# A change to a kernel

A Trainium2 kernel in raw Bass. Each change is traced through the code before it is run; then its result is given, and at the end why.

## The inputs

From the reference program:

~~~python
D_MODEL = 1024
BATCH = 1
SEQ = 1024
DEPTH = 2
DEC_BATCH = 8
DEC_SEQ = 1
PAST_LEN = 4096
PAGE_SIZE = 128
N_META = 16
N_A_LAYERS = DEPTH // 2
N_B_LAYERS = DEPTH - N_A_LAYERS
POOL_WINDOWS = (2, 4, 8, 16)
N_POOL_GROUPS = len(POOL_WINDOWS)
POOL_GROUP = D_MODEL // N_POOL_GROUPS
POOL_HIST = max(POOL_WINDOWS) - 1
N_HEADS = 8
QK_NOPE = 128
QK_ROPE = 64
V_HEAD = 128
Q_LORA = 384
KV_LORA = 256
ROPE_THETA = 10000.0
D_FF = -(-8 * D_MODEL // (3 * 256)) * 256
ALPHA = (2 * DEPTH) ** 0.25
BETA = (8 * DEPTH) ** -0.25
Q_BLOCK = 128
LN_EPS = 1e-5
RMS_EPS = 1e-6
SM_SCALE = (QK_NOPE + QK_ROPE) ** -0.5
kernel_name = "yoco_pool_mla_decoder_step"
_drawn_inputs = setup_inputs
def setup_inputs(seed: int = 0) -> dict:
    key = jax.random.key(seed)
    ks = jax.random.split(key, 24)
    n_pages = PAST_LEN // PAGE_SIZE
    n_used = DEC_BATCH * n_pages
    n_pool_pages = n_used + n_used // 4
    def nrm(k, shape, scale):
        return jax.random.normal(k, shape, jnp.float32) * scale
    page_table = jax.random.permutation(ks[5], n_pool_pages)[:n_used].reshape(DEC_BATCH, n_pages).astype(jnp.int32)
    return {
        'x_prompt': nrm(ks[0], (BATCH, SEQ, D_MODEL), 1.0),
        'x_sample': nrm(ks[1], (DEC_BATCH, DEC_SEQ, D_MODEL), 1.0),
        'state_pool': nrm(ks[2], (N_A_LAYERS, DEC_BATCH, POOL_HIST, D_MODEL), 1.0),
        'cache_ckv': nrm(ks[3], (n_pool_pages, PAGE_SIZE, KV_LORA), 1.0),
        'cache_kpe': nrm(ks[4], (n_pool_pages, PAGE_SIZE, QK_ROPE), 1.0),
        'page_table': page_table,
        'meta_tokens': nrm(ks[6], (N_META, D_MODEL), 1.0),
        'ln_g': 1.0 + nrm(ks[7], (DEPTH, 2, D_MODEL), 0.01),
        'ln_b': nrm(ks[8], (DEPTH, 2, D_MODEL), 0.01),
        'pool_w': nrm(ks[9], (N_A_LAYERS, N_POOL_GROUPS, POOL_GROUP, POOL_GROUP), POOL_GROUP ** -0.5 * BETA),
        'pool_scale': 1.0 + nrm(ks[10], (N_A_LAYERS, D_MODEL), 0.1),
        'w_gate': nrm(ks[11], (DEPTH, D_MODEL, D_FF), D_MODEL ** -0.5),
        'w_up': nrm(ks[12], (DEPTH, D_MODEL, D_FF), D_MODEL ** -0.5),
        'w_down': nrm(ks[13], (DEPTH, D_FF, D_MODEL), D_FF ** -0.5 * BETA),
        'wq_a': nrm(ks[14], (N_B_LAYERS, D_MODEL, Q_LORA), D_MODEL ** -0.5),
        'q_norm': 1.0 + nrm(ks[15], (N_B_LAYERS, Q_LORA), 0.01),
        'wq_b': nrm(ks[16], (N_B_LAYERS, Q_LORA, N_HEADS * (QK_NOPE + QK_ROPE)), Q_LORA ** -0.5),
        'wo': nrm(ks[17], (N_B_LAYERS, N_HEADS * V_HEAD, D_MODEL), (N_HEADS * V_HEAD) ** -0.5 * BETA),
        'wkv_a': nrm(ks[18], (D_MODEL, KV_LORA + QK_ROPE), D_MODEL ** -0.5),
        'kv_norm': 1.0 + nrm(ks[19], (KV_LORA,), 0.01),
        'wkv_b': nrm(ks[20], (KV_LORA, N_HEADS, QK_NOPE + V_HEAD), KV_LORA ** -0.5),
    }
def setup_inputs(seed=0):
    import zlib
    import numpy as np
    out = dict(_drawn_inputs(seed))
    spreads = {}
    factors = {'cache_ckv': 5.899,
     'cache_kpe': 8.0,
     'ln_g': 2.744,
     'ln_b': 2.685,
     'q_norm': 8.0,
     'kv_norm': 5.781}
    for name, (base, spread) in spreads.items():
        noise = np.random.default_rng([zlib.crc32(name.encode()), seed]).standard_normal(out[name].shape)
        drawn = base * np.exp(spread * noise) if base else spread * noise
        out[name] = __import__('jax').numpy.asarray(drawn.astype(out[name].dtype))
    for name, factor in factors.items():
        out[name] = (out[name] * factor).astype(out[name].dtype)
    return out
~~~

## The kernel

This version passes the check below. Parts that the changes do not touch are left out, as marked.

~~~python
from contextlib import ExitStack
import numpy as np
import concourse.bass as bass
from concourse import mybir
from concourse.alu_op_type import AluOpType as ALU
F32 = mybir.dt.float32
F32R = mybir.dt.float32r
I32 = mybir.dt.int32
ACT = mybir.ActivationFunctionType
AX = mybir.AxisListType
P = 128
BANK = 512
LO = 64
# ... lines 14 to 25 left out
        self.at, n = {}, 0
# ... lines 27 to 36 left out
def kept_constants(n_heads, n_samples, past, half, scale):
# ... lines 38 to 44 left out
    rows = np.arange(64)
# ... lines 46 to 61 left out
    nt = ns + nm
# ... lines 63 to 85 left out
    tiles = seq // P
# ... lines 87 to 93 left out
def rope_columns(seq, nm, half, scale):
    cos, sin = rope_angles(nm + np.arange(seq), half)
# ... lines 96 to 98 left out
PARTS = 3
class Sems:
    STAGES = ("mix", "ffn0", "att", "ffn1")
    def __init__(self, ctx, nc, tiles, steps):
        self.ctx, self.nc, self.made = ctx, nc, {}
        rows = tiles + 1
# ... lines 105 to 111 stand in the diff
        ffn.update({n: 2 * (PARTS + 1) * steps for n in ("h_hi", "h_lo")})
        self.totals = {"mix": every, "ffn0": ffn, "att": every, "ffn1": ffn}
# ... lines 114 to 117 left out
        before = self.STAGES[:self.STAGES.index(stage)]
# ... lines 119 to 124 left out
    def at(self, name, n):
        return self[name], self.shared(name)[1] + n
class Chain:
    def __init__(self, eng, sem, base=0):
        self.eng, self.sem, self.base, self.n = eng, sem, base, 0
    def link(self, ins):
        ins.then_inc(self.sem, 1)
        self.n += 1
        self.eng.wait_ge(self.sem, self.base + self.n)
# ... lines 134 to 142 left out
def product(pe, out, still, moving, start, stop):
    pe.matmul(out, still[0], moving[0], start=start, stop=False)
    pe.matmul(out, still[0], moving[1], start=False, stop=False)
    return pe.matmul(out, still[1], moving[0], start=False, stop=stop)
def product_tail(pe, out, still, moving, start, stop):
    pe.matmul(out, still, moving[0], start=start, stop=False)
    return pe.matmul(out, still, moving[1], start=False, stop=stop)
# ... lines 150 to 166 left out
def unit_bank(u):
    return UNIT_BANKS[u % 3]
def pe_unit_free(pe, k, ph, u):
    if not isinstance(u, int) or u >= 3:
        pe.wait_ge(*k.s.at(ph + "_unit_taken", u - 2))
def dve_add_unit(dve, k, ph, u, t, e, nt, scaled, chain):
# ... lines 173 to 175 left out
    ps = k.ps[:, unit_bank(2 * t + e), :]
    def add(part):
        if scaled:
            return dve.scalar_tensor_tensor(out=row, in0=row, scalar=ALPHA, in1=part, op0=ALU.mult, op1=ALU.add)
        return dve.tensor_tensor(row, row, part, ALU.add)
    if t < k.tiles:
        add(ps).then_inc(s[ph + "_unit_taken"], 1)
        return
    chain.link(add(ps[0:nt]))
    dve.tensor_tensor(row, row, ps[LO:LO + nt], ALU.add).then_inc(s[ph + "_unit_taken"], 1)
# ... lines 186 to 189 left out
    st = k.stats[:, t % 2]
# ... lines 191 to 207 left out
def dve_row_scale(dve, k, ph, t, nt, chain):
# ... lines 209 to 213 left out
    dve.tensor_scalar(k.shift[0:n, col], k.mean_var[0:n, t, 0:1], k.scale[0:n, col], -1.0,
                      ALU.mult, ALU.mult).then_inc(k.s[ph + "_scale"], 1)
# ... lines 216 to 221 left out
def pool_gain_bias(pool, k, ph, t, nt):
# ... lines 223 to 227 left out
    pool.tensor_tensor(row, row, k.gain[0:n, :], ALU.mult).then_inc(k.s[ph + "_gained"], 1)
    pool.wait_ge(*k.s.at(ph + "_gained", t + 1))
    pool.tensor_tensor(row, row, k.bias[0:n, :], ALU.add).then_inc(k.s[ph + "_rows"], 1)
def sp_load_gain(sp, k, ph, layer, which):
    sp.dma_start(k.gain[:, :], k.ln_g[layer, which, :].partition_broadcast(P)).then_inc(k.s[ph + "_gain_in"], 16)
    sp.dma_start(k.bias[:, :], k.ln_b[layer, which, :].partition_broadcast(P)).then_inc(k.s[ph + "_gain_in"], 16)
# ... lines 234 to 277 left out
def pe_norm_stage(pe, k, ph, nt, units, turn, between=None):
    for step in range(k.tiles + 4):
        if step <= k.tiles:
            units(step)
        if between is not None:
            between(step)
        if turn and 3 <= step:
            pe_turn(pe, k, ph, step - 3, nt)
def act_norm_stage(act, k, ph, nt, turn, extra=None):
    for step in range(k.tiles + 4):
# ... lines 288 to 295 left out
def dve_norm_stage(dve, k, ph, nt, turn, scaled, unit0=0, extra=None):
    chain = Chain(dve, *k.s.at(ph + "_norm_steps", 0))
    for step in range(k.tiles + 5):
        if turn and 4 <= step:
            dve_turned_lo(dve, k, ph, step - 4, nt)
        if extra is not None:
            extra(step)
        if step <= k.tiles:
            t = step
            for e in range(2):
                dve_add_unit(dve, k, ph, unit0 + 2 * t + e, t, e, nt, scaled, chain)
            dve_row_stats(dve, k, ph, t, nt, chain, unit0 + 2 * t + 2)
        if 1 <= step <= k.tiles + 1:
            dve_row_scale(dve, k, ph, step - 1, nt, chain)
# ... lines 310 to 312 left out
def mixer_sp(sp, k):
    s = k.s
    nt = k.ns + k.nm
# ... lines 316 to 331 left out
    sp.dma_start(k.pool_prompt[0, 0], k.x_prompt[0, k.seq - 15:k.seq, :]).then_inc(s["stored"], 16)
# ... lines 333 to 353 left out
def mixer_pe(pe, k):
    s, nt = k.s, k.ns + k.nm
# ... lines 356 to 358 left out
    def pool_half(t, half):
# ... lines 360 to 366 left out
        for j in range(4):
            kc = 4 * half + j
# ... lines 369 to 381 left out
    def unit(t, e):
# ... lines 383 to 387 left out
        for g in (2 * e, 2 * e + 1):
            cols = slice((g % 2) * 256, (g % 2 + 1) * 256)
            for h in range(2):
                kc = 2 * g + h
# ... lines 392 to 408 left out
    nt = k.ns + k.nm
# ... lines 410 to 433 left out
def mixer_dve(dve, k):
# ... lines 435 to 453 left out
    dve_norm_stage(dve, k, "mix", k.ns + k.nm, True, True, extra=extra)
# ... lines 455 to 459 left out
    pool_norm_stage(pool, k, "mix", k.ns + k.nm)
class Ffn:
# ... lines 462 to 467 stand in the diff
    def s(self, name):
        return self.k.s[self.name(name)]
    def part(self, p):
        width = -(-(self.k.seq + self.nt) // (2 * PARTS)) * 2
        return p * width, min((p + 1) * width, self.k.seq + self.nt)
    def pieces(self, p):
        a, b = self.part(p)
        if b <= self.k.seq:
            return [(0, 0, b - a, a)]
        return [(0, 0, self.k.seq - a, a), (1, self.k.seq - a, b - a, 0)]
    def h_view(self, par, part, slot, piece):
        where, a, b, at = piece
        if where == 0:
            return self.k.h[:, par, part, slot, at:at + b - a]
        return self.k.h_tail[:, par, slot, part * LO:part * LO + b - a]
    def h_count(self, q):
        chunk, r = q // PARTS, q % PARTS
        return (PARTS + 1) * chunk + r + 1 + (r == PARTS - 1)
    def steps_of(self, eng, body, last):
        body(0, 0)
        with eng.Fori(0, (self.steps - 3) // 2) as j:
            body(2 * j + 1, 1)
            body(2 * j + 2, 0)
        for st in range(self.steps - 2, self.steps):
            body(st, st % 2)
        last()
    def raw(self, i):
        return self.k.raw[:, i % 3, :]
    def wgu(self, st, c_slot, m, part):
# ... lines 497 to 503 left out
    def sp(self, sp):
        k = self.k
        def tile(st, i, src):
# ... lines 507 to 511 left out
            if not (isinstance(st, int) and 6 * st + i < 3):
                sp.wait_ge(*self.k.s.at(self.name("w_lo"), 6 * st + i - 2))
# ... lines 514 to 518 left out
        def down(c, i):
            return self.raw(i), k.w_down[self.layer][bass.ts(c, P), :]
        def body(st, par):
            if isinstance(st, int) and st == 0:
                plan = [("g", 0), ("g", 1), ("g", 2)]
            elif isinstance(st, int) and st == self.steps - 1:
# ... lines 525 to 527 left out
            for n, (kind, c) in enumerate(plan):
                for m in range(2):
                    i = 2 * n + m
                    tile(st, i, gate_up(c, m, i) if kind == "g" else down(c + m, i))
        self.steps_of(sp, body, lambda: sp_load_gain(sp, k, self.ph, self.layer, 1))
    def latent_products(self, pe):
        def between(step):
            if step >= self.k.tiles + 2:
# ... lines 536 to 543 stand in the diff
            eng.wait_ge(*self.k.s.at(self.name("raw_in%d" % (i % 3)), 16 * (2 * st + i // 3 + 1)))
            hi_part(eng, hi, self.raw(i)).then_inc(self.s("w_hi"), 1)
        else:
            eng.wait_ge(*self.k.s.at(self.name("w_hi"), 6 * st + i + 1))
            lo_part(eng, lo, self.raw(i), hi).then_inc(self.s("w_lo"), 1)
    def split_gate_up(self, eng, st, i, c, slot, act):
        if act and not (isinstance(c, int) and c < 2):
            eng.wait_ge(*self.k.s.at(self.name("gu_done"), PARTS * c - PARTS))
# ... lines 552 to 557 stand in the diff
        for m in range(2):
            self.split_tile(eng, st, i + m, self.k.wd[:, 0, m, :], self.k.wd[:, 1, m, :], act)
    def weights(self, eng, st, chunk_slot, act):
        first = isinstance(st, int) and st == 0
        last = isinstance(st, int) and st == self.steps - 1
        if chunk_slot == 0:
            if first:
                self.split_gate_up(eng, 0, 2, 1, 1, act)
            else:
                self.split_gate_up(eng, st, 0, 2 * st + 1, 1, act)
# ... lines 568 to 573 stand in the diff
        g = PARTS * slot + p
        if isinstance(st, int) and st == 0 and slot == 0:
            pe.wait_ge(*k.s.at(self.x_ph + "_turned_lo", (2 * k.tiles - 2, 2 * k.tiles, 2 * k.tiles + 1)[p]))
        if p == 0:
            ready = (2 + 2 * slot) if isinstance(st, int) and st == 0 else 6 * st + 2 * slot
            pe.wait_ge(*self.k.s.at(self.name("w_lo"), ready))
        if not (isinstance(st, int) and st == 0 and g < 2):
            pe.wait_ge(*self.k.s.at(self.name("h_mul"), 2 * PARTS * st + g - 1))
        a, b = self.part(p)
        for m in range(2):
            for kc in range(k.kc):
                mm = product(pe, ps[:, 2 * (g % 2) + m, 0:b - a],
                             (self.wgu(st, slot, m, 0)[:, kc, :], self.wgu(st, slot, m, 1)[:, kc, :]),
                             (k.xt_hi[:, kc, a:b], k.xt_lo[:, kc, a:b]), kc == 0, kc == k.kc - 1)
        mm.then_inc(self.s("gu_done"), 1)
    def first_product(self, pe, p):
        self.gate_up(pe, 0, 0, p)
    def pe(self, pe):
        k, nt, ps = self.k, self.nt, self.k.ps
# ... lines 593 to 600 stand in the diff
                out = ps[:, unit_bank(2 * t + e), :]
                cols = slice(e * BANK, (e + 1) * BANK)
                for c in range(2):
                    w = (k.wd[:, 0, c, cols], k.wd[:, 1, c, cols])
                    if t < k.tiles:
                        rows = slice(t * P, (t + 1) * P)
                        mm = product(pe, out, (k.h[:, par, 0, c, rows], k.h[:, par, 1, c, rows]), w, c == 0, c == 1)
# ... lines 608 to 624 stand in the diff
        def silu(st, slot, p):
            g = PARTS * slot + p
            n = 2 * PARTS * st + g
            a, b = self.part(p)
            act.wait_ge(*self.k.s.at(self.name("gu_done"), n + 1))
            if not (isinstance(n, int) and n < 2):
                act.wait_ge(*self.k.s.at(self.name("h_mul"), n - 1))
            act.activation(k.silu[:, g % 2, 0:b - a], k.ps[:, 2 * (g % 2), 0:b - a], ACT.Silu).then_inc(self.s("silu"), 1)
        def hidden_hi(st, slot, p, par):
            g = PARTS * slot + p
            act.wait_ge(*self.k.s.at(self.name("h_mul"), 2 * PARTS * st + g + 1))
            if not (isinstance(st, int) and st < 2) and slot == 0 and p == 0:
                act.wait_ge(*self.k.s.at(self.name("unit_done"), 18 * (st - 1)))
            for piece in self.pieces(p):
                hi_part(act, self.h_view(par, 0, slot, piece), k.hidden[:, g % 2, piece[1]:piece[2]])\
                    .then_inc(self.s("h_hi"), 1)
        def body(st, par):
            if self.layer == 1 and isinstance(st, int) and st == 0:
                act.wait_ge(*k.s.at("att_unit_done", 2 * (k.tiles + 1)))
            for slot in range(2):
                self.weights(act, st, slot, True)
                for p in range(PARTS):
                    silu(st, slot, p)
                    hidden_hi(st, slot, p, par)
            if isinstance(st, int) and st == 0:
                for t in range(k.tiles + 1):
                    row = rows_of(k, t, nt)
# ... lines 652 to 658 stand in the diff
        k, nt = self.k, self.nt
        def mul(st, slot, p):
            g = PARTS * slot + p
            n = 2 * PARTS * st + g
            a, b = self.part(p)
            dve.wait_ge(*self.k.s.at(self.name("silu"), n + 1))
            if not (isinstance(n, int) and n < 2):
                dve.wait_ge(*self.k.s.at(self.name("h_lo"), 2 * (PARTS + 1) * st + self.h_count(g - 2)))
            dve.tensor_tensor(k.hidden[:, g % 2, 0:b - a], k.silu[:, g % 2, 0:b - a], k.ps[:, 2 * (g % 2) + 1, 0:b - a],
                              ALU.mult).then_inc(self.s("h_mul"), 1)
        def hidden_lo(st, slot, p, par):
            g = PARTS * slot + p
            dve.wait_ge(*self.k.s.at(self.name("h_hi"), 2 * (PARTS + 1) * st + self.h_count(g)))
            for piece in self.pieces(p):
                lo_part(dve, self.h_view(par, 1, slot, piece), k.hidden[:, g % 2, piece[1]:piece[2]],
                        self.h_view(par, 0, slot, piece)).then_inc(self.s("h_lo"), 1)
        def body(st, par):
            for slot in range(2):
                self.weights(dve, st, slot, False)
# ... lines 678 to 684 stand in the diff
                dve.wait_ge(*self.k.s.at(self.name("x_scaled"), k.tiles + 1))
            for t in range(k.tiles + 1):
# ... lines 687 to 694 stand in the diff
        pool_norm_stage(pool, self.k, self.ph, self.nt)
def results_sp(sp, k):
# ... lines 697 to 708 left out
def latent_width(k, u):
    return k.kv_w if u <= k.tiles else k.q_w
def latent_sp(sp, k):
    s = k.s
    sp.wait_ge(*s.at("ffn0_w_lo", 6 * k.ffn[0].steps))
    for n in range(2 * 4):
        if n >= 4:
            sp.wait_ge(s["lat_w_lo"], n - 3)
        w, width = (k.wkv_a, k.kv_w) if n < 4 else (k.wq_a[0], k.q_w)
        sp.dma_start(k.lat_raw(n), w.rearrange("(c p) e -> p c e", p=P)[:, 2 * (n % 4):2 * (n % 4) + 2, :])\
          .then_inc(s["lat_raw_in%d" % (n % 4)], 16)
        if n == 3:
            sp.wait_ge(*s.at("ffn0_rows", k.tiles + 1))
            sp.dma_start(k.rope_rows[:, :, :], k.in_rope_rows.rearrange("p (t c) -> p t c", t=k.tiles + 1))\
              .then_inc(s["lat_tables_in"], 16)
            sp.dma_start(k.kv_gain[:, :], k.kv_norm.partition_broadcast(P)).then_inc(s["lat_tables_in"], 16)
            sp.dma_start(k.q_gain[:, :], k.q_norm[0, :].partition_broadcast(P)).then_inc(s["lat_tables_in"], 16)
    sp.dma_start(k.x_spill.rearrange("(t p) d -> p t d", p=P), k.x_main[:, :, :]).then_inc(s["spilled"], 16)
    for t in range(k.tiles + 1):
        sp.wait_ge(s["lat_ready"], t + 1)
        row = k.lat_row[:, t % 3, :]
        if t < k.tiles:
            at = slice(k.nm + t * P, k.nm + (t + 1) * P)
# ... lines 732 to 741 left out
def latent_split(eng, k, n, act):
    s = k.s
    hi, lo = k.lat_w(n)
# ... lines 745 to 751 stand in the diff
    else:
        eng.wait_ge(s["lat_w_hi"], n + 1)
        lo_part(eng, lo, k.lat_raw(n), hi).then_inc(s["lat_w_lo"], 1)
def latent_unit(pe, k, u):
# ... lines 756 to 762 stand in the diff
    if u < half:
        pe.wait_ge(*s.at("ffn0_turned_lo", min(2 * t + 2, 2 * k.tiles + 1)))
    pe_unit_free(pe, k, "lat", u)
    bank = unit_bank(u)
    for kc in range(k.kc):
        hi, lo = k.lat_w(4 * (u // half) + kc // 2)
        wt = (hi[:, kc % 2, :], lo[:, kc % 2, :])
        if t < k.tiles:
            rows = slice(t * P, (t + 1) * P)
            mm = product(pe, k.ps[:, bank, 0:w], (k.xt_hi[:, kc, rows], k.xt_lo[:, kc, rows]), wt,
                         kc == 0, kc == k.kc - 1)
        else:
            mm = product_tail(pe, k.ps[0:LO + nt, bank, 0:w], k.xt_tail[:, kc, 0:LO + nt], wt,
                              kc == 0, kc == k.kc - 1)
    mm.then_inc(s["lat_unit_done"], 1)
def latent_pe(pe, k):
    s, nt = k.s, k.ns + k.nm
# ... lines 780 to 790 left out
    for step in range(2, latent_tasks(k) + 3):
# ... lines 792 to 795 left out
def latent_parts(k, u):
    half, nt = k.tiles + 1, k.ns + k.nm
    t, b0 = u % half, LAT_BLOCKS * (u // half)
    n = P if t < k.tiles else nt
    ps = k.ps[:, u % 4, 0:LAT_BLOCKS * n].rearrange("p (b n) -> p b n", b=LAT_BLOCKS)
    blocks = slice(b0, b0 + LAT_BLOCKS)
    if t < k.tiles:
        cols = slice(k.nm + t * P, k.nm + (t + 1) * P)
        return ps, k.lat[:, 0, blocks, cols], k.lat[:, 1, blocks, cols], None
    return ps[:, :, k.ns:nt], k.lat[:, 0, blocks, 0:k.nm], k.lat[:, 1, blocks, 0:k.nm], (ps[:, :, 0:k.ns], k.lat_s[:, blocks, :])
def latent_act(act, k):
    s, nt, half = k.s, k.ns + k.nm, k.tiles + 1
# ... lines 808 to 814 stand in the diff
            rms = k.rank if u < half else k.q_w
            act.wait_ge(s["lat_unit_taken"], u + 1)
# ... lines 817 to 821 left out
            act.activation(k.lat_row[0:n, u % 3, 0:rms], k.lat_in[0:n, u % 2, 0:rms], ACT.Square,
                           accum_out=k.lat_ss[0:n, u:u + 1]).then_inc(s["lat_square"], 1)
# ... lines 824 to 831 stand in the diff
            src, hi, lo, sample = latent_parts(k, v)
            if v == 0:
                act.wait_ge(s["lat_pads"], 2)
            hi_part(act, hi, src).then_inc(s["lat_hi"], 1)
def latent_dve(dve, k):
    s, nt, half = k.s, k.ns + k.nm, k.tiles + 1
    chain = Chain(dve, s["lat_steps"])
    def take(u):
        t, w = u % half, latent_width(k, u)
        dve.wait_ge(s["lat_unit_done"], u + 1)
        ps = k.ps[:, unit_bank(u), 0:w]
# ... lines 843 to 850 left out
    def finish(u):
# ... lines 852 to 869 left out
        ins = dve.tensor_tensor(out[:, r:r + 2 * h], x[:, r:r + 2 * h], table[:, 0:2 * h], ALU.mult)
        dve.tensor_tensor(k.rope_tmp[0:n, 0:h], x[:, r + h:r + 2 * h], table[:, 2 * h:3 * h], ALU.mult)
        chain.link(dve.tensor_tensor(k.rope_tmp[0:n, h:2 * h], x[:, r:r + h], table[:, 3 * h:4 * h], ALU.mult))
        chain.link(dve.tensor_tensor(out[:, r:r + 2 * h], out[:, r:r + 2 * h], k.rope_tmp[0:n, 0:2 * h], ALU.add))
        dve.tensor_copy(out[:, r + 2 * h:r + 4 * h], out[:, r:r + 2 * h]).then_inc(s["lat_ready"], 1)
    def lo(u):
        dve.wait_ge(s["lat_hi"], u + 1)
        src, hi, lo, sample = latent_parts(k, u)
        if sample is not None:
            dve.tensor_copy(sample[1], sample[0])
# ... lines 880 to 897 stand in the diff
def values_slot(h):
    return h % 3
# ... lines 900 to 988 left out
def split_own(eng, k, h, act):
    s = k.s
    for n, (raw, parts) in enumerate(((k.wn_raw(h), k.wn), (k.wk_raw(h), k.wk))):
        if act:
            if n == 0:
                eng.wait_ge(*s.at("lat_raw_in%d" % (h % 2), 32 + 32 * (h // 2 + 1)))
                if h:
                    last = max(v for u, v in k.unit_no.items() if u[0] in ("qn", "kn") and u[1] == h - 1)
                    eng.wait_ge(s["hd_unit_done"], last + 1)
# ... lines 998 to 1030 left out
        cols = slice(t * BANK, (t + 1) * BANK)
        return k.ps[:, bank, :], k.qn[:, h % 2, 0, cols], k.qn[:, h % 2, 1, cols]
    w = k.keys // 3
    cols = slice(t * w, (t + 1) * w)
# ... lines 1035 to 1045 left out
def heads_pe(pe, k):
# ... lines 1047 to 1131 left out
    def new_scores():
        pe.wait_ge(s["sq_taken"], 6 * (k.heads // 2))
        for b in range(k.ns):
            for m in range(3):
                rows = slice(0, 64 if m == 2 else P)
# ... lines 1137 to 1243 left out
def heads_act(act, k):
# ... lines 1245 to 1262 left out
    def rotary_query(h):
# ... lines 1264 to 1266 left out
        for t in range(2):
            cols = slice(t * BANK, (t + 1) * BANK)
            rows = slice(64 * half, 64 * half + 64)
            act.wait_ge(s["qp_steps"], 4 * (h // 2) + 2 * t + 2)
            hi_part(act, k.qp[rows, half, cols], k.rotated[rows, t, :]).then_inc(s["qp_hi"], 1)
# ... lines 1272 to 1340 left out
    cols = slice((m % 2) * P, (m % 2 + 1) * P)
    src = k.ps[:, 5 + g % 2, place * P:(place + count) * P].rearrange("p (b n) -> p b n", b=count)
    return src, k.pt[:, 0, slot:slot + count, cols], k.pt[:, 1, slot:slot + count, cols]
def heads_dve(dve, k):
    s = k.s
    def unit(u):
        kind, h, t, bank = u
        number = k.unit_no[u[:3]]
        if kind == "qp":
# ... lines 1350 to 1355 left out
            dve.tensor_tensor(rotated, k.ps[:, bank, :], k.rope_cols[:, 0, cols], ALU.mult).then_inc(s["hd_unit_lo"], 1)
            dve.tensor_tensor(k.swapped[t], k.swapped[t], k.rope_cols[:, 1, cols], ALU.mult).then_inc(s["qp_steps"], 1)
            dve.wait_ge(s["hd_unit_lo"], number + 1)
            dve.wait_ge(s["qp_steps"], 4 * h + 2 * t + 1)
            dve.tensor_tensor(rotated, rotated, k.swapped[t], ALU.add).then_inc(s["qp_steps"], 1)
# ... lines 1361 to 1375 left out
    def rotary_query(h):
        half = h % 2
        rows, others = slice(64 * half, 64 * half + 64), slice(64 - 64 * half, 128 - 64 * half)
        for t in range(2):
            cols = slice(t * BANK, (t + 1) * BANK)
            dve.wait_ge(s["qp_hi"], 2 * h + t + 1)
            lo_part(dve, k.qp[others, half, cols], k.rotated[rows, t, :], k.qp[rows, half, cols]).then_inc(s["qp_lo"], 1)
    def sample_queries(j):
        dve.wait_ge(s["sq_copied"], 5 * j + 4)
        src = k.ps[:, 7, 256:272].rearrange("p (h b) -> p h b", h=2)
        dve.tensor_scalar(k.sq_nope, src, k.sm_scale, None, ALU.mult).then_inc(s["sq_taken"], 1)
        o = KEPT.at["rope_sample"][0]
        cos, sin = k.kept[:, o:o + 1], k.kept[:, o + 1:o + 2]
        dve.tensor_scalar(k.sq_swapped, k.sq_swapped, sin, k.sm_scale, ALU.mult, ALU.mult).then_inc(s["sq_steps"], 1)
        dve.tensor_scalar(k.sq_rotated, k.ps[:, 7, 272:280], cos, k.sm_scale, ALU.mult, ALU.mult).then_inc(s["sq_steps"], 1)
        dve.wait_ge(s["sq_steps"], 3 * j + 2)
        dve.tensor_tensor(k.sq_rotated, k.sq_rotated, k.sq_swapped, ALU.add).then_inc(s["sq_steps"], 1)
# ... lines 1393 to 1399 left out
    def row_max(m):
# ... lines 1401 to 1406 left out
        last = k.ps[:, b0 + pieces - 1, w - masked:w]
        dve.tensor_tensor(last, last, k.kept[:, o:o + masked], ALU.add).then_inc(s["masked"], 1)
# ... lines 1409 to 1411 left out
    def normalise(m):
# ... lines 1413 to 1417 left out
        dve.tensor_scalar(p, p, k.row_inv[:, m % 2:m % 2 + 1], None, ALU.mult).then_inc(s["p_ready"], 1)
# ... lines 1419 to 1465 left out
def heads_pool(pool, k):
    pool.wait_ge(k.s["lat_unit_done"], latent_tasks(k))
    for part in range(2):
        pool.memset(k.pt[:, part, EXTRA_SLOT, 0:P].bitcast(F32), 0.0).then_inc(k.s["extra_zero"], 1)
        for slot in range(3):
            pool.memset(k.v[:, part, slot, 0, :].bitcast(F32), 0.0).then_inc(k.s["extra_zero"], 1)
# ... lines 1472 to 1479 left out
CHUNKS, LAG = 8, 3
BAND, BAND_HI, BAND_LO = 184, 56, 120
KEY_BANKS = (0, 1, 2, 7)
SCORE_BANK, VALUE_BANK, SMALL_BANK, PROB_BANK, TAIL_BANK = 3, 4, 5, 6, 7
def page_index_dve(dve, k):
# ... lines 1485 to 1487 left out
    for q in range(4):
        rows = slice(32 * q, 32 * q + 32)
# ... lines 1490 to 1501 left out
def split_outputs(k, eng, b, c, act):
# ... lines 1503 to 1507 left out
    if act:
        if h == 0:
            eng.wait_ge(k.s["dpv_done"], 7 * CHUNKS)
        hi_part(eng, k.xt_hi[:, h, 0:k.seq], k.ot[:, h, :]).then_inc(k.s["o_hi"], 1)
    else:
        eng.wait_ge(k.s["o_hi"], h + 1)
        if h == k.heads - 1:
            eng.wait_ge(k.s["dpv_done"], 7 * CHUNKS + 1)
        lo_part(eng, k.xt_lo[:, h, 0:k.seq], k.ot[:, h, :], k.xt_hi[:, h, 0:k.seq]).then_inc(k.s["o_lo"], 1)
def output_of(b):
    return 2 <= b <= 9
def decode_sp(sp, k):
# ... lines 1520 to 1526 left out
    for b in range(1, 8):
        sp.wait_ge(s["late_taken"], 2 * b)
        sp.dma_start(k.ckv_new, k.ckv_sample[b:b + 1, 0, :]).then_inc(s["new_in"], 16)
    sp.wait_ge(s["dc_lo"], k.ns * CHUNKS)
# ... lines 1531 to 1568 left out
def decode_pe(pe, k):
# ... lines 1570 to 1583 left out
    def scores(b, c):
# ... lines 1585 to 1591 left out
        for m in range(3):
# ... lines 1593 to 1597 left out
            else:
                for par in range(2):
                    part = out.rearrange("p (m a n) -> p m a n", m=2, a=2)[:, :, par, :]
# ... lines 1601 to 1604 left out
    def values(b, par, c):
        vb, vc, v = before_value(b, c)
        slot = vb % 2
        if vc == 0:
            pe.wait_ge(s["dpt_lo"], vb + 1)
            if vb:
                pe.wait_ge(s["do_steps"], 4 * vb)
# ... lines 1612 to 1615 left out
        mm.then_inc(s["dpv_done"], 1)
    def small(b, n):
        return 1 + 3 * b + n
    def max_row(b):
        pe.wait_ge(s["row_max"], b + 1)
        if b:
            pe.wait_ge(s["late_taken"], 2 * b)
# ... lines 1623 to 1650 left out
    def turn_output(b):
        pe.wait_ge(s["out_norm"], b + 1)
# ... lines 1653 to 1688 left out
def decode_act(act, k):
    s = k.s
    def step(b, par, c, keys, sc, va):
# ... lines 1692 to 1700 left out
        if c == 2 and softmax_of(b):
            act.wait_ge(s["dp_turned"], b)
            if b >= 2:
                act.wait_ge(s["dpv_done"], CHUNKS * (b - 1))
# ... lines 1705 to 1709 left out
        if c == 0 and keys:
            if b:
                act.wait_ge(s["kt_used"], 3 * CHUNKS * b)
            hi_part(act, k.band_q[:, :, BAND_HI:BAND_HI + 8], k.q_of(b)).then_inc(s["band_hi"], 1)
        if c == 0 and softmax_of(b):
            act.wait_ge(s["kt_used"], 3 * CHUNKS * b)
            act.activation(k.scores_s, k.ps[0:64, SCORE_BANK, :], ACT.Copy).then_inc(s["ds_steps"], 1)
        if c == 1 and softmax_of(b):
            act.wait_ge(s["neg_taken"], b)
            if b >= 2:
                act.wait_ge(s["late_taken"], 2 * (b - 1))
# ... lines 1721 to 1725 left out
        if keys:
            v = CHUNKS * b + c
            if v >= 2 * CHUNKS:
                act.wait_ge(s["dpv_done"], v - 2 * CHUNKS + 1)
            act.wait_ge(s["cache_in%d" % (c % 4)], 32 * (2 * b + c // 4 + 1))
            hi_part(act, k.values[:, par, c, :, 0:256], k.cache_raw(c % 4)[:, 0:1024].rearrange("p (i e) -> p i e", i=4))\
# ... lines 1732 to 1737 left out
def decode_dve(dve, k):
    s = k.s
    def step(b, par, c, keys, sc, va):
        def key_lo(m):
# ... lines 1742 to 1747 stand in the diff
            dve.wait_ge(s["small"], 1 + 3 * (b - 1) + 1)
            dve.tensor_reduce(k.max_head, k.ps[0:1, SMALL_BANK, 0:64].rearrange("p (c h) -> p h c", c=CHUNKS), AX.X,
                              ALU.max).then_inc(s["dmax_steps"], 1)
            dve.wait_ge(s["dmax_steps"], b)
            tile = k.max_tile.rearrange("p (c h) -> p c h", c=CHUNKS)
            dve.tensor_tensor(tile, k.max_head.unsqueeze(1).to_broadcast([1, CHUNKS, 8]),
                              k.new_s[:, bass.ts(b - 1, 8)].unsqueeze(1).to_broadcast([1, CHUNKS, 8]), ALU.max)\
# ... lines 1755 to 1766 left out
        if c == 0 and softmax_of(b):
            dve.wait_ge(s["ds_steps"], b)
            dve.tensor_tensor(k.scores_s, k.scores_s, k.ps[64:128, SCORE_BANK, :], ALU.add).then_inc(s["ds_taken"], 1)
            dve.wait_ge(s["ds_taken"], b)
            dve.tensor_reduce(k.max_col[:, 0:1], k.scores_s, AX.X, ALU.max).then_inc(s["row_max"], 1)
        if c == 1 and softmax_of(b):
            dve.wait_ge(s["small"], 1 + 3 * (b - 1) + 2)
            dve.tensor_scalar(k.neg_m, k.ps[0:64, SMALL_BANK, 64:65], -1.0, None, ALU.mult).then_inc(s["neg_taken"], 1)
            if b > 1:
                dve.wait_ge(s["new_p"], b - 1)
# ... lines 1777 to 1797 stand in the diff
        if c == 4 and softmax_of(b):
            dve.wait_ge(s["small"], 1 + 3 * (b - 1) + 3)
            dve.reciprocal(k.sum_inv, k.ps[0:8, SMALL_BANK, 65:66]).then_inc(s["late_taken"], 1)
            dve.tensor_copy(k.new_out, k.ps[0:8, SMALL_BANK, 256:512]).then_inc(s["late_taken"], 1)
        if keys:
            dve.wait_ge(s["dc_hi"], CHUNKS * b + c + 1)
            lo_part(dve, k.values[:, par, c, :, 256:512], k.cache_raw(c % 4)[:, 0:1024].rearrange("p (i e) -> p i e", i=4),
                    k.values[:, par, c, :, 0:256]).then_inc(s["dc_lo"], 1)
        split_outputs(k, dve, b, c, False)
    decode_steps(step)
def samples_operand(dve, k):
# ... lines 1809 to 1813 left out
    lo_part(dve, k.xt_tail[:, :, LO:LO + k.ns], src, k.xt_tail[:, :, 0:k.ns]).then_inc(s["o_tail"], 1)
def project_sp(sp, k):
    s = k.s
    sp.wait_ge(s["dc_lo"], k.ns * CHUNKS)
# ... lines 1818 to 1836 left out
def project_pe(pe, k):
    s, ns = k.s, k.ns
    def units(t):
        for e in range(2):
# ... lines 1841 to 1847 left out
            for c in range(k.heads):
# ... lines 1849 to 1851 left out
                if t < k.tiles:
                    rows = slice(t * P, (t + 1) * P)
# ... lines 1854 to 1858 left out
def project_act(act, k):
    act.wait_ge(k.s["dpv_done"], k.ns * CHUNKS)
# ... lines 1861 to 1871 left out
def trunk(nc, k):
    k.ns, k.nm = k.x_sample.shape[0], k.meta_tokens.shape[0]
    k.seq, k.d = k.x_prompt.shape[1:]
    k.tiles, k.kc = k.seq // P, k.d // P
    k.ff = k.w_gate.shape[2]
    k.rank, k.rope, k.heads = k.kv_norm.shape[0], k.cache_kpe.shape[2], k.wkv_b.shape[1]
    k.kv_w, k.q_w = k.rank + k.rope, k.wq_a.shape[2]
# ... lines 1879 to 1881 left out
    nt = k.ns + k.nm
    k.n_stored = 0
    with ExitStack() as ctx:
        sb = lambda name, shape, dt: ctx.enter_context(nc.sbuf_tensor(name, shape, dt))
        k.s = Sems(ctx, nc, k.tiles, k.ff // (2 * P))
        XT = 2 * k.kc * (k.seq + nt)
        R_SIZE, TW = XT + 20480, LO + nt
        split = sb("split", [P, R_SIZE + k.kc * TW], F32R)
        plain = sb("plain", [P, 18224], F32)
        k.ps = ctx.enter_context(nc.psum_tensor("ps", [P, 8, BANK], F32))
        def cut(t, at, *dims):
            n = int(np.prod(dims))
            v = t[:, at:at + n]
            names = "abcde"[:len(dims)]
            return v.rearrange("p (%s) -> p %s" % (" ".join(names), " ".join(names)),
                               **{x: y for x, y in zip(names[:-1], dims[:-1])}) if len(dims) > 1 else v
        k.split, k.plain, k.cut = split, plain, cut
        k.xt_hi, k.xt_lo = cut(split, 0, k.kc, k.seq + nt), cut(split, XT // 2, k.kc, k.seq + nt)
        k.wgu = cut(split, XT, 2, 2, 2, k.kc, P)
        k.wgu_first = cut(split, XT + 16384, 2, 2, k.kc, P)
        k.wd = cut(split, XT + 8192, 2, 2, k.d)
        k.h = cut(split, XT + 12288, 2, 2, 2, k.seq)
        k.xt_tail = cut(split, R_SIZE, k.kc, TW)
        k.h_tail = cut(split, R_SIZE, 2, 2, TW)
# ... lines 1906 to 1924 left out
        k.stats, k.mean_var = cut(plain, M2, 2, 2, 6), cut(plain, M2 + 24, k.tiles + 1, 2)
        smalls = ["root", "var_eps", "scale", "shift", "newton"]
# ... lines 1927 to 1940 stand in the diff
        LAT = R_SIZE - 2 * 6 * k.keys
        k.lat = cut(split, LAT, 2, 6, k.keys)
        k.lat_in, k.lat_row = cut(plain, TMP, 2, 384), cut(plain, TMP + 768, 3, 384)
        k.rope_rows = cut(plain, GB, k.tiles + 1, 2 * k.rope)
        k.kv_gain, k.q_gain = cut(plain, GB + 1152, k.rank), cut(plain, GB + 1152 + 256, k.q_w)
# ... lines 1946 to 1950 left out
        at = [0]
        def take(*dims):
            v = cut(split, at[0], *dims)
# ... lines 1954 to 1980 left out
        at[0] = 0
        k.values, k.key_t, k.band_q, k.prob_t = take(2, CHUNKS, 4, 512), take(2, 1280), take(4, BAND), take(4, P)
        assert at[0] <= R_SIZE
        at = [GB]
# ... lines 1985 to 1989 left out
        k.new_out, k.out_rows = take_plain(256)[0:8], take_plain(256)[0:8]
# ... lines 1991 to 1995 left out
        k.neg_m, k.exp_sum, k.sum_inv = take_plain(1)[0:64], take_plain(1)[0:64], take_plain(1)[0:8]
# ... lines 1997 to 2009 left out
        ffn = k.ffn = [Ffn(k, 0, nt), Ffn(k, 1, k.ns)]
# ... lines 2011 to 2066 left out
def shapes_and_constants(a):
    b, seq, d = a["x_prompt"].shape
# ... lines 2069 to 2101 left out
~~~

## The check

Each version is built for the chip and then run in the instruction-level simulator with its race detector on. The run must end, and the outputs must be finite and agree with the reference within bounds. A version can fail by a data race, a semaphore race, a deadlock, NaN or inf, wrong values, a read of memory that it has not written, or a refusal by the build. The simulator fills memory that was never written with NaN and refuses most reads of bytes that still belong to an earlier tile. The race detector takes semaphore waits and drains, with what follows from them, as order. Queue order serves between TensorE's matmuls and transposes, except in the row-tile case below; on another engine it does not order a compute instruction's write after an earlier compute instruction's read, whatever the distance. It also counts as data races, when nothing orders them, two engines on one PSUM bank and 32-partition quadrant, reads included; two matmuls from different row tiles of one tiling mode into one bank and quadrant; and two Pool instructions in which different Q7 cores both read or both write the same 16 partitions, the cores being counted from each operand's start partition. A wait on an engine's compute instruction covers its earlier compute instructions. Most reads of SBUF or PSUM bytes last written under another tensor's name are refused, padding included.

## Change 1, to the kernel above

~~~diff
--- before.py
+++ after.py
@@ -105,7 +105,8 @@
         every = {n: rows for n in ("stats", "root", "scale", "normed", "gained", "rows")}
         every.update({n: 2 * tiles + 1 for n in ("turned", "turned_hi", "turned_lo")})
         every.update(gain_in=32, norm_steps=7 * rows + 2, unit_done=2 * rows, unit_taken=2 * rows)
-        ffn = dict(every, unit_done=2 * rows * steps, unit_taken=2 * rows * steps, steps=2 * steps - 2, x_scaled=rows)
+        ffn = dict(every, unit_done=2 * rows * (steps - 1), unit_taken=2 * rows * (steps - 1), steps=2 * steps - 4,
+                   x_scaled=rows)
         ffn.update({"raw_in%d" % i: 2 * 16 * steps for i in range(3)})
         ffn.update({n: 6 * steps for n in ("w_hi", "w_lo")})
         ffn.update({n: 2 * PARTS * steps for n in ("gu_done", "silu", "h_mul")})
@@ -462,6 +463,7 @@
     def __init__(self, k, layer, nt):
         self.k, self.layer, self.nt, self.ph = k, layer, nt, "ffn%d" % layer
         self.steps = k.ff // (2 * P)
+        self.groups = self.steps - 1
         self.x_ph = ("mix", "att")[layer]
     def name(self, name):
         return self.ph + "_" + name
@@ -536,8 +538,8 @@
                 latent_unit(pe, self.k, step - self.k.tiles - 2)
         return between if self.layer == 0 else None
     def latent_weights(self, eng, step, act):
-        if self.layer == 0 and step == 3:
-            for n in range(4):
+        if self.layer == 0 and step in (3, self.k.tiles + 1):
+            for n in ((0, 1) if step == 3 else (2, 3, 4, 5)):
                 latent_split(eng, self.k, n, act)
     def split_tile(self, eng, st, i, hi, lo, act):
         if act:
@@ -552,6 +554,14 @@
         for m in range(2):
             hi, lo = (self.k.wgu[:, slot, m, q].rearrange("p c n -> p (c n)") for q in range(2))
             self.split_tile(eng, st, i + m, hi, lo, act)
+    def wd_last(self, q, c):
+        return self.k.wgu[:, 0, c, q].rearrange("p c n -> p (c n)")
+    def split_down_last(self, eng, act):
+        st = self.steps - 1
+        if act:
+            eng.wait_ge(*self.k.s.at(self.name("gu_done"), PARTS * (2 * st + 1)))
+        for m in range(2):
+            self.split_tile(eng, st, 4 + m, self.wd_last(0, m), self.wd_last(1, m), act)
     def split_down(self, eng, st, i, group, act):
         if act and not (isinstance(group, int) and group < 1):
             eng.wait_ge(*self.k.s.at(self.name("unit_done"), 18 * group))
@@ -568,6 +578,8 @@
                 self.split_down(eng, st, 2, st - 1, act)
         elif not last:
             self.split_gate_up(eng, st, 4, 2 * st + 2, 0, act)
+        else:
+            self.split_down_last(eng, act)
     def gate_up(self, pe, st, slot, p):
         k, ps = self.k, self.k.ps
         c = 2 * st + slot
@@ -593,8 +605,7 @@
         def down(group, par, t):
             if t == 0:
                 pe.wait_ge(*self.k.s.at(self.name("h_lo"), 2 * (PARTS + 1) * (group + 1)))
-                pe.wait_ge(*self.k.s.at(self.name("w_lo"), 6 * group + 10 if not (isinstance(group, int) and group == self.steps - 1)
-                           else 6 * self.steps))
+                pe.wait_ge(*self.k.s.at(self.name("w_lo"), 6 * group + 10))
             for e in range(2):
                 u = 18 * group + 2 * t + e
                 pe_unit_free(pe, k, self.ph, u)
@@ -608,17 +619,37 @@
                     else:
                         mm = product_tail(pe, out[0:LO + nt], k.h_tail[:, par, c, 0:LO + nt], w, c == 0, c == 1)
                 mm.then_inc(self.s("unit_done"), 1)
+        def down_last(t):
+            st = self.steps - 1
+            if t == 0:
+                pe.wait_ge(*self.k.s.at(self.name("w_lo"), 6 * self.steps))
+            p = next(p for p in range(PARTS) if min((t + 1) * P, k.seq) <= self.part(p)[1])
+            pe.wait_ge(*self.k.s.at(self.name("h_lo"), 2 * (PARTS + 1) * st + self.h_count(PARTS + (p if t < k.tiles else 2))))
+            for e in range(2):
+                u = 18 * (self.groups - 1) + 2 * t + e
+                pe_unit_free(pe, k, self.ph, u)
+                out = ps[:, unit_bank(2 * t + e), :]
+                cols = slice(e * BANK, (e + 1) * BANK)
+                for n in range(4):
+                    par, c = (st - 1 + n // 2) % 2, n % 2
+                    w = (k.wd[:, 0, c, cols], k.wd[:, 1, c, cols]) if n < 2 else \
+                        (self.wd_last(0, c)[:, cols], self.wd_last(1, c)[:, cols])
+                    if t < k.tiles:
+                        rows = slice(t * P, (t + 1) * P)
+                        mm = product(pe, out, (k.h[:, par, 0, c, rows], k.h[:, par, 1, c, rows]), w, n == 0, n == 3)
+                    else:
+                        mm = product_tail(pe, out[0:LO + nt], k.h_tail[:, par, c, 0:LO + nt], w, n == 0, n == 3)
+                mm.then_inc(self.s("unit_done"), 1)
         def body(st, par):
             for slot in range(2):
                 for p in range(PARTS):
                     if not (isinstance(st, int) and st == 0 and slot == 0 and p < PARTS - 1):
                         self.gate_up(pe, st, slot, p)
-            if isinstance(st, int) and st == 0:
+            if isinstance(st, int) and st in (0, self.steps - 1):
                 return
             for t in range(k.tiles + 1):
                 down(st - 1, 1 - par, t)
-        last = self.steps - 1
-        self.steps_of(pe, body, lambda: pe_norm_stage(pe, k, self.ph, nt, lambda t: down(last, last % 2, t),
+        self.steps_of(pe, body, lambda: pe_norm_stage(pe, k, self.ph, nt, down_last,
                                                       self.layer == 0, self.latent_products(pe)))
     def act(self, act):
         k, nt = self.k, self.nt
@@ -652,7 +683,6 @@
                     act.wait_ge(*k.s.at(self.x_ph + "_turned", 17))
                     act.activation(row, row, ACT.Copy, scale=ALPHA).then_inc(self.s("x_scaled"), 1)
         def last():
-            self.split_down(act, self.steps - 1, 4, self.steps - 1, True)
             act_norm_stage(act, k, self.ph, nt, self.layer == 0, lambda step: self.latent_weights(act, step, True))
         self.steps_of(act, body, last)
     def dve(self, dve):
@@ -678,7 +708,7 @@
                 for p in range(PARTS):
                     mul(st, slot, p)
                     hidden_lo(st, slot, p, par)
-            if isinstance(st, int) and st == 0:
+            if isinstance(st, int) and st in (0, self.steps - 1):
                 return
             chain = Chain(dve, *k.s.at(self.name("steps"), 2 * st - 2))
             if isinstance(st, int) and st == 1 or not isinstance(st, int):
@@ -687,8 +717,7 @@
                 for e in range(2):
                     dve_add_unit(dve, k, self.ph, 18 * (st - 1) + 2 * t + e, t, e, nt, False, chain)
         def last():
-            self.split_down(dve, self.steps - 1, 4, self.steps - 1, False)
-            dve_norm_stage(dve, k, self.ph, nt, self.layer == 0, False, unit0=18 * (self.steps - 1),
+            dve_norm_stage(dve, k, self.ph, nt, self.layer == 0, False, unit0=18 * (self.groups - 1),
                            extra=lambda step: self.latent_weights(dve, step, False))
         self.steps_of(dve, body, last)
     def pool(self, pool):
@@ -745,7 +774,9 @@
     if act:
         if n == 0:
             eng.wait_ge(*s.at("ffn0_gu_done", 2 * PARTS * k.ffn[0].steps))
-        if n == 5:
+        if n == 2:
+            eng.wait_ge(*s.at("ffn0_unit_done", 18 * k.ffn[0].groups))
+        if n == 6:
             eng.wait_ge(s["lat_unit_done"], k.tiles + 1)
         eng.wait_ge(s["lat_raw_in%d" % (n % 4)], 16 * (n // 4 + 1))
         hi_part(eng, hi, k.lat_raw(n)).then_inc(s["lat_w_hi"], 1)
@@ -756,7 +787,7 @@
     s, nt, half = k.s, k.ns + k.nm, k.tiles + 1
     t, w = u % half, latent_width(k, u)
     if u == 0:
-        pe.wait_ge(*s.at("ffn0_unit_taken", 18 * k.ffn[0].steps))
+        pe.wait_ge(*s.at("ffn0_unit_taken", 18 * k.ffn[0].groups))
         pe.wait_ge(s["lat_w_lo"], 4)
     if u == half:
         pe.wait_ge(s["lat_w_lo"], 8)
@@ -808,7 +839,7 @@
     for step in range(latent_tasks(k) + 3):
         u = step
         if u == half:
-            for p in range(5, 8):
+            for p in range(6, 8):
                 latent_split(act, k, p, True)
         if u < latent_tasks(k):
             n = P if u % half < k.tiles else nt
@@ -824,8 +855,6 @@
             act.wait_ge(s["lat_square"], u + 1)
             act.activation(k.lat_root[0:n, u:u + 1], k.lat_ss[0:n, u:u + 1], ACT.Sqrt, bias=k.rms_eps[0:n, 0:1],
                            scale=1.0 / rms).then_inc(s["lat_root"], 1)
-            if u == 4:
-                latent_split(act, k, 4, True)
         if step >= 3:
             v = step - 3
             act.wait_ge(s["lat_turned"], v + 1)
@@ -880,18 +909,16 @@
         lo_part(dve, lo, src, hi).then_inc(s["lat_lo"], 1)
     for step in range(latent_tasks(k) + 4):
         if step == half:
-            for p in range(5, 8):
+            for p in range(6, 8):
                 latent_split(dve, k, p, False)
         if step < latent_tasks(k):
             take(step)
-            if step == 4:
-                latent_split(dve, k, 4, False)
         if 1 <= step <= latent_tasks(k):
             finish(step - 1)
         if step >= 4:
             lo(step - 4)
 def latent_pool(pool, k):
-    pool.wait_ge(*k.s.at("ffn0_unit_done", 18 * k.ffn[0].steps))
+    pool.wait_ge(*k.s.at("ffn0_unit_done", 18 * k.ffn[0].groups))
     end = k.nm + k.seq
     for part in range(2):
         pool.memset(k.lat[:, part, 0:LAT_BLOCKS, end:k.keys].bitcast(F32), 0.0).then_inc(k.s["lat_pads"], 1)
@@ -1742,6 +1769,21 @@
             dve.wait_ge(s["kt_hi"], 3 * (CHUNKS * b + c) + m + 1)
             src, hi, lo = key_part(k, c, m)
             lo_part(dve, lo, src, hi).then_inc(s["kt_lo"], 1)
+        if c == LAG and output_of(b):
+            dve.wait_ge(s["dpv_done"], CHUNKS * (b - 1))
+            ps = k.ps[:, VALUE_BANK, :]
+            dve.wait_ge(s["late_taken"], 2 * (b - 1))
+            base = 4 * (b - 2)
+            rows = k.out_rows
+            def add(part, n):
+                dve.wait_ge(s["do_steps"], base + n)
+                return dve.tensor_tensor(rows, rows, part, ALU.add)
+            dve.tensor_tensor(rows, k.new_out, ps[0:8, 0:256], ALU.add).then_inc(s["do_steps"], 1)
+            add(ps[0:8, 256:512], 1).then_inc(s["do_steps"], 1)
+            add(ps[64:72, 0:256], 2).then_inc(s["do_steps"], 1)
+            add(ps[64:72, 256:512], 3).then_inc(s["do_steps"], 1)
+            dve.wait_ge(s["do_steps"], base + 4)
+            dve.tensor_scalar(rows, rows, k.sum_inv, None, ALU.mult).then_inc(s["out_norm"], 1)
         if keys:
             key_lo(0)
         if c == 1 and softmax_of(b):
@@ -1777,21 +1819,6 @@
             dve.wait_ge(s["max_tiled"], b)
             dve.tensor_tensor(k.new_diff, k.new_s[:, bass.ts(b - 1, 8)], k.max_tile[:, 0:8], ALU.subtract)\
                .then_inc(s["new_d"], 1)
-        if c == LAG and output_of(b):
-            dve.wait_ge(s["dpv_done"], CHUNKS * (b - 1))
-            ps = k.ps[:, VALUE_BANK, :]
-            dve.wait_ge(s["late_taken"], 2 * (b - 1))
-            base = 4 * (b - 2)
-            rows = k.out_rows
-            def add(part, n):
-                dve.wait_ge(s["do_steps"], base + n)
-                return dve.tensor_tensor(rows, rows, part, ALU.add)
-            dve.tensor_tensor(rows, k.new_out, ps[0:8, 0:256], ALU.add).then_inc(s["do_steps"], 1)
-            add(ps[0:8, 256:512], 1).then_inc(s["do_steps"], 1)
-            add(ps[64:72, 0:256], 2).then_inc(s["do_steps"], 1)
-            add(ps[64:72, 256:512], 3).then_inc(s["do_steps"], 1)
-            dve.wait_ge(s["do_steps"], base + 4)
-            dve.tensor_scalar(rows, rows, k.sum_inv, None, ALU.mult).then_inc(s["out_norm"], 1)
         if c == 4 and output_of(b):
             dve.wait_ge(s["out_turned"], b - 1)
             dve.tensor_copy(k.out_of(b - 2), k.ps[:, SMALL_BANK, 80:96]).then_inc(s["out_taken"], 1)
@@ -1927,14 +1954,11 @@
         k.root, k.var_eps, k.scale, k.shift, k.newton = (cut(plain, M2 + 42 + 9 * i, k.tiles + 1) for i in range(5))
         k.ln_eps, k.rms_eps = cut(plain, M2 + 87, 1), cut(plain, M2 + 88, 1)
         k.m3 = M2 + 89
-        kva, cqa = cut(split, XT, 2, k.kc, k.kv_w), cut(split, XT, 2, 6, k.q_w)
-        cqb = cut(split, XT + 2 * k.kc * k.kv_w, 2, 2, k.q_w)
+        LAT_W = (XT + 4096, XT + 5632, XT + 10976, XT + 12512, XT, XT + 1536, XT + 4096, XT + 5632)
         def lat_w(n):
-            if n < 4:
-                return [kva[:, q, 2 * n:2 * n + 2, :] for q in range(2)]
-            if n == 4:
-                return [cqb[:, q] for q in range(2)]
-            return [cqa[:, q, 2 * (n - 5):2 * (n - 5) + 2, :] for q in range(2)]
+            w = k.kv_w if n < 4 else k.q_w
+            both = cut(split, LAT_W[n], 2, 2, w)
+            return [both[:, q] for q in range(2)]
         k.lat_w = lat_w
         k.lat_raw = lambda n: cut(plain, 8192 + 768 * (n % 4), 2, k.kv_w if n < 4 else k.q_w)
         k.keys = -(-(k.nm + k.seq) // (3 * 32)) * 96
~~~

### Trace

1. Hunks in order.
 - `Sems`: `unit_done`, `unit_taken` and `steps` totals of the ffn stages shrink.
 - `Ffn.__init__`: `groups = steps - 1`.
 - `latent_weights`: splits n = 0, 1 at step 3 and n = 2, 3, 4, 5 at step `tiles + 1`.
 - `wd_last`, `split_down_last`: the last down chunk goes into `wgu` slot 0.
 - `weights`: calls it in the last step.
 - `down`: its wait loses the last-group case.
 - `down_last` and PE `body`: groups 9 and 10 accumulate in one PSUM unit.
 - ACT and DVE `last`, DVE `body`: the old last `split_down` and the step-10 adds go.
 - `latent_split`: waits at n = 2 and n = 6.
 - `latent_unit`, `latent_pool`: counts use `groups`.
 - `latent_act`, `latent_dve`: n = 4 leaves, the range becomes 6 to 7.
 - `decode_dve`: the output block moves before `key_lo(0)`.
 - `trunk`: new `LAT_W` offsets.

2. Numbers. `D_FF` = 2816, so steps = 11 and groups = 10. nt = 24, XT = 16*1048 = 16768, R_SIZE = 37248. Relative to XT: `wgu` 0..8192 (slot 0 is 0..4096), `wd` 8192..12288, `h` par 0 12288..16384, par 1 16384..20480. keys = 1056, so `lat` starts at 24576 = XT + 7808 and ends at XT + 20480.

3. Semaphore totals. Downs run for groups 0 to 8 in bodies 1 to 9 (162 units) and `down_last` adds 18, giving 180 = 18*10. The DVE chain base `2 * st - 2` covers bodies 1 to 9, 18 links, equal to `2 * steps - 4` = 18. The counts agree.

4. Does `split_down_last` overwrite weights still in use? ACT waits `gu_done` 3*(2*10+1) = 63. Those are all parts up to chunk 20, the last reader of slot 0; chunk 21 reads slot 1. Raw indices 4 and 5 give `w_hi`/`w_lo` 65 and 66. They follow indices 0, 1 and `split_down(..., 2, st - 1)` in order. Can that wait block PE? `gate_up(10, 0, 2)` needs `h_mul` 61, made by the slot-0 loop that precedes the wait. It closes.

5. `down_last`. n = 0, 1 uses par (10-1)%2 = 1 with `wd`, which is group 9. n = 2, 3 uses par 0 with `wd_last`, group 10. `h_lo` waits are 80 + h_count(3..5) = 85, 86 and 88, each following the parts that cover the rows. `start` falls on n == 0 and `stop` on n == 3. The unit index 162 + 2t + e is congruent to 2t + e mod 3, so bank and free count match. `hidden_hi` at st 10 waits `unit_done` 162, which covers group 8, the previous reader of par 0. The waits match.

6. Latent weight space. n = 0: 4096..5376. n = 1: 5632..6912. n = 2: 10976..12256. n = 3: 12512..13792. n = 4: 0..1536. n = 5: 1536..3072. n = 6: 4096..5632. n = 7: 5632..7168. n = 0, 1 sit in `wgu` slot 1, free after `gu_done` 66, which n == 0 waits for. n = 2 and 3 overlap `wd` and `h`, and n = 4 and 5 overlap `wd_last`; ACT's wait at n == 2 for `unit_done` 180 orders them. Do n = 2, 3 meet `lat`? Part 0 block 3 begins at 7808 + 3*1056 = 10976. If LAT_BLOCKS is 3 (its definition is left out, but 384 columns make three blocks of 128), that is second-half space. It is written only after `lat_turned`, behind the first-half products on PE. The pad memset stops at block 2, column 1056, which is 10976. No overlap.

7. Can the splits at step 9 get their raw data? ACT's `latent_split` for n = 4 waits `s.at`-free `lat_raw_in0` at 16*(4//4+1) = 32. `lat_raw_in0` gets 16 from the SP load of n = 0 and the next 16 from the load of n = 4. In `latent_sp` the load of n = 4 follows, on the same SP program, the block `if n == 3: sp.wait_ge(*s.at("ffn0_rows", k.tiles + 1))`. So n = 4 is not issued before all nine `ffn0_rows` increments, row tile t = 8 included.

8. Who makes the ninth `ffn0_rows`? `pool_gain_bias` makes one per t, on the final `tensor_tensor(row, row, k.bias...)`. Tile 8 must first be normalised from the scale and shift that `dve_row_scale` writes, whose last instruction increments `ffn0_scale`. The waits between scale, normed and gained are in left-out lines, but the data needs them.

9. When does DVE run `dve_row_scale` for t = 8? In `dve_norm_stage` the loop body is `dve_turned_lo`, then `extra(step)`, then the adds, then `if 1 <= step <= k.tiles + 1: dve_row_scale(... step - 1 ...)`. t = 8 belongs to step 9, after `extra(9)`.

10. `extra(9)` on DVE is `latent_weights(dve, 9, False)`. Since 9 = `k.tiles + 1`, it calls `latent_split` for n = 2, 3, 4, 5. n = 2 and 3 pass: their raw loads precede SP's rows wait, and ACT's `unit_done` 180 is reached by PE at step 8. For n = 4 DVE executes `eng.wait_ge(s["lat_w_hi"], n + 1)`, i.e. 5. The fifth increment is ACT's `hi_part` of n = 4, behind `lat_raw_in0` >= 32.

11. The cycle: DVE at `lat_w_hi` 5 waits for ACT's n = 4 split. That waits for SP's n = 4 load. SP waits for `ffn0_rows` 9. Pool's tile 8 waits for the normalised row, which waits for `ffn0_scale` of tile 8. DVE issues that only after `lat_w_hi` 5. Does the left-out order inside `act_norm_stage` matter? No: even if ACT normalised before its extra, the scale for t = 8 is still missing. In the old code only n = 0 to 3 were split here, whose loads come before the rows wait, and n = 4 was split at latent unit 4, after the norm stage.

12. Remaining places. PE's `latent_unit(0)` at step 10 needs `lat_w_lo` 4, which n = 0 to 3 supply. The second half needs 8, with n = 6, 7 split at `half`; ACT's n == 6 wait for `lat_unit_done` 9 protects XT+4096. The decode block now waits `dpv_done` 8*(b-1) before `key_lo(0)`; `late_taken` 2*(b-1) comes from the previous sample's c == 4. Whether PE supplies `dpv_done` without this key part rests on left-out PE lines, so it stays open, and it is later than step 11.

13. Weighing. Layout, counts and the merged accumulation hold on the printed lines. The cycle of step 11 exists on every schedule and is met in the tail of the first ffn stage, before any output. The forecast is a run that stops with DVE, ACT, SP and Pool waiting on each other.

Verdict before the run: it deadlocks (chance of passing: 3 in 100).

### Result

The version deadlocked.

~~~text
DeadlockException: Deadlock detected!
simulate(): machine quiescent with 67 timeline(s) still parked — deadlock:
  core 0 I-12090: parked on SemWait { wait: SyncWait { sync_type: semaphore, id: 122, ant_name: Some("lat_raw_in0"), wait_mode: sem_ge_imm, wait_value: Some(32), wait_reg: None }, receive_overhead_ns: 8 }
  core 0 I-15397: parked on SemWait { wait: SyncWait { sync_type: semaphore, id: 218, ant_name: Some("lat_w_hi"), wait_mode: sem_ge_imm, wait_value: Some(5), wait_reg: None }, receive_overhead_ns: 7 }
[cut]
~~~

## Trying a fix

Step 11 found this cycle. ACT's I-12090, parked on `lat_raw_in0` at 32, is the n = 4 split waiting for its raw load; I-15397, on `lat_w_hi` at 5, is DVE's matching wait. The message is cut there. SP should load n = 4 and 5 before its `ffn0_rows` wait.

~~~diff
--- before.py
+++ after.py
@@ -747,5 +747,5 @@
         sp.dma_start(k.lat_raw(n), w.rearrange("(c p) e -> p c e", p=P)[:, 2 * (n % 4):2 * (n % 4) + 2, :])\
           .then_inc(s["lat_raw_in%d" % (n % 4)], 16)
-        if n == 3:
+        if n == 5:
             sp.wait_ge(*s.at("ffn0_rows", k.tiles + 1))
             sp.dma_start(k.rope_rows[:, :, :], k.in_rope_rows.rearrange("p (t c) -> p t c", t=k.tiles + 1))\
~~~

Loads 4 and 5 then need only `lat_w_lo` 1 and 2, made by the step 3 splits, so DVE passes step 9 and scales tile 8. The tables keep their rows wait and total of 48; loads 6 and 7 stay behind it. The wider raws likely lie inside the finished ffn raw area, whose cut is left out. The moved decode block, which rests on left-out PE lines, is the larger remaining risk. Chance of passing: 84 in 100.

The patched version passed the check.

The run confirms the patch: with the rows wait at `if n == 5:`, loads 4 and 5 precede it and the deadlock is gone. The patched version was not run on a chip. The patch cures the fault and keeps every hunk of the change; the table loads now queue behind loads 4 and 5. That the wider raws fit the finished ffn area was a guess at left-out lines. No run tested the moved decode block alone.

## Why change 1 failed

The deciding rule is code order: an engine's program stops at an unmet wait, so a load behind one cannot serve a split on which that wait depends. The rule follows from each engine having its own instruction stream.

In the original kernel the early splits were n = 0 to 3, loaded before the rows wait, and n = 4 came at latent unit 4, after the norm stage.

The debugging page of the Trainium skill names unsatisfiable semaphore waits as a cause of hangs, so a chip should hang too (not run).

The trace in hindsight. The forecast was right. Steps 7 to 11 decided it, and they hold. Steps 8 and 11 rested partly on left-out lines of the scale-to-row chain, which the cure by moving only the rows wait and the table loads behind it supports. Step 6 guessed LAT_BLOCKS as 3, and step 12 left open whether PE supplies `dpv_done` before `key_lo(0)`. Step 13's "before any output" is too strong: `mixer_sp` issues the copy from `k.x_prompt` into `k.pool_prompt`, counted on `stored`, in the stage before. The patched version keeps the new layout and the moved decode block, so the simulator finds no fault in the two together.

To carry over. When a weight split moves earlier into another stage's loop, follow its load back through the DMA-issuing program. Check that no wait ahead of that load needs work the splitting engine issues after the new place.
